# A change to a kernel

A Trainium2 kernel in raw Bass. Each change is traced through the code before it is run; then its result is given, and at the end why.

## The inputs

From the reference program:

~~~python
D_MODEL = 1024
BATCH = 1
SEQ = 256
DEPTH = 2
HEAD_DIM = 64
N_Q_HEADS = 8
N_KV_HEADS = 2
GQA_GROUP = N_Q_HEADS // N_KV_HEADS
WINDOW = 128
ROPE_THETA = 10000.0
RET_HEADS = 4
RET_QK_DIM = 128
RET_V_DIM = 2 * RET_QK_DIM
RET_CHUNK = 128
RET_THETA = 10000.0
D_FF = 4 * D_MODEL
EPS = 1e-6
ATT_Q = N_Q_HEADS * HEAD_DIM
ATT_KV = N_KV_HEADS * HEAD_DIM
RET_QK = RET_HEADS * RET_QK_DIM
RET_V = RET_HEADS * RET_V_DIM
SPLIT_SIZES = (ATT_Q, ATT_KV, ATT_KV, RET_QK, RET_QK, RET_V, RET_V, D_MODEL, D_MODEL)
W_IN = sum(SPLIT_SIZES)
SPLIT_POINTS = tuple(int(v) for v in np.cumsum(SPLIT_SIZES)[:-1])
ATT_WIDTH = D_MODEL // 2
HEAD_DIM_2 = 128
ATT_HEADS = ATT_WIDTH // HEAD_DIM_2
ROT_DIM = HEAD_DIM_2 // 4
ROPE_THETA_2 = 500000.0
MOBA_BLOCK = 256
MOBA_TOPK = 3
Q_CHUNK = 128
POOL_WIDTH = D_MODEL // 2
POOL_WINDOWS = (2, 4, 8, 16)
POOL_GROUPS = len(POOL_WINDOWS)
POOL_GROUP_W = POOL_WIDTH // POOL_GROUPS
EVEN_IN = 4 * ATT_WIDTH + 2 * POOL_WIDTH
S5_STATE = 64
def setup_inputs(seed=0):
    out = dict(first_inputs(seed))
    for name, value in second_inputs(seed + 1).items():
        if name != "x":
            out[name + "_2"] = value
    return out
def setup_inputs(seed=0):
    import zlib
    import numpy as np
    out = dict(_drawn_inputs(seed))
    spreads = {}
    factors = {'o_lam_re_2': 8.0,
     'o_b_re_2': 2.979,
     'o_b_im_2': 3.315,
     'o_c_re_2': 2.919,
     'o_c_im_2': 3.127,
     'o_glu_b_2': 8.0,
     'o_ln_b_2': 8.0}
    for name, (base, spread) in spreads.items():
        noise = np.random.default_rng([zlib.crc32(name.encode()), seed]).standard_normal(out[name].shape)
        drawn = base * np.exp(spread * noise) if base else spread * noise
        out[name] = jnp.asarray(drawn.astype(out[name].dtype))
    for name, factor in factors.items():
        out[name] = (out[name] * factor).astype(out[name].dtype)
    return out
~~~

## The kernel

This version passes the check below. Parts that the changes do not touch are left out, as marked.

~~~python
from contextlib import ExitStack
import concourse.bass as bass
import numpy as np
from concourse import mybir
F32 = mybir.dt.float32
F32R = mybir.dt.float32r
ALU = mybir.AluOpType
ACT = mybir.ActivationFunctionType
AX_X = mybir.AxisListType.X
P = 128
D = 1024
SEQ = 256
DEPTH = 2
T = SEQ // P
KD = D // P
COLS = 512
KP = 4
EPS = 1e-6
FF = 4 * D
F_GROUPS = FF // COLS
HEAD = 64
Q_HEADS = 8
KV_HEADS = 2
PAIRS = Q_HEADS // 2
RET_HEADS = 4
RET_QK = 128
RET_V = 256
ATT2_HEADS = 4
ROT2 = 32
POOL_WINDOWS = (2, 4, 8, 16)
POOL_PAD = 16
# ... lines 32 to 34 left out
CONV_K = 31
PE_CONV = 2
CHUNK = 11
CHUNKS = -(-PE_CONV * CONV_K // CHUNK)
HALF = 4
TWO_PI = 6.2831850
TO_TURNS = float(np.float32(1.0 / (2.0 * np.pi)))
ROUND = 12582912.0
NEG = -1e30
RQ, RK, AQ, AKV, RV0, RV1, RG0, RG1, GA0, GA1, GB0, GB1 = range(12)
W_IN_START = (768, 1280, 0, 512, 1792, 2304, 2816, 3328, 3840, 4352, 4864, 5376)
W_IN_GROUPS = len(W_IN_START)
AKV_WIDTH = 256
PIECE_A = 2 * W_IN_GROUPS
PIECE_B = PIECE_A + 2
PIECE_O = PIECE_B + 4
PIECE_MLP = PIECE_O + 4
UP_PIECE = [PIECE_MLP] + [PIECE_MLP + 4 * f - 2 for f in range(1, F_GROUPS)]
DOWN_PIECE = [PIECE_MLP + 4 + 4 * f for f in range(F_GROUPS - 1)] + [PIECE_MLP + 4 * F_GROUPS - 2]
ARENA = 19968
PIECES = PIECE_MLP + 4 * F_GROUPS
USE_YA = W_IN_GROUPS
USE_YB = USE_YA + 2
USE_O = USE_YB + 2
USE_UP = USE_O + 2
USES = USE_UP + F_GROUPS
E_PIECE = DEPTH * PIECES
E_OUT_PIECE = E_PIECE + 12
O_PIECE = E_OUT_PIECE + 4
GLU_PIECE = O_PIECE + 10
PW_PIECE = GLU_PIECE + 2
O_OUT_PIECE = PW_PIECE + 1
ALL_PIECES = O_OUT_PIECE + 4
E_USE = DEPTH * USES
E_OUT_USE = E_USE + 6
O_USE = E_OUT_USE + 2
GLU_USE = O_USE + 5
PW_USE = GLU_USE + 2
O_OUT_USE = PW_USE + 1
SU, CA, CB, GC, GD = range(5)
O_START = (0, 1024, 1536, 512, 2048)
NORMS = 2 * DEPTH + 5
POOL_PIECES = (O_OUT_PIECE, O_OUT_PIECE + 1)
RAW_RING = 2
SPLIT_RING = 3
AHEAD = 2
V_MIX, V_MLP, V_PRE, V_LRE, V_LIM, V_PSC, V_D, V_GLUB, V_LNG, V_LNB, V_ROWS = (
    0, 16, 32, 48, 64, 80, 84, 88, 96, 100, 104)
KEPT_TABLES = ("ident", "minus_half", "odd_group_row", "odd_group_state")
# ... lines 84 to 88 left out
    def by_tile(a):
        return np.concatenate([a[t * P:(t + 1) * P] for t in range(T)], axis=1)
# ... lines 91 to 104 left out
    before = np.where(part[None, :] > part[:, None], 0.0, NEG)
# ... lines 106 to 110 left out
    first = np.arange(POOL_PAD)
# ... lines 112 to 116 left out
    at, where = 0, {}
# ... lines 118 to 122 left out
def build_program(nc, ins, consts, where, out):
    ctx = ExitStack()
    with ctx:
        def sb(name, shape, dt=F32):
            return ctx.enter_context(nc.sbuf_tensor(name, shape, dt))
        def sem(name):
            return ctx.enter_context(nc.semaphore(name))
        const = sb("const", [P, consts.shape[1]])
        def tab(name):
            a, b = where[name]
            return const[:, a:b]
        ident = tab("ident")
        FIRST_TABLES = where[KEPT_TABLES[-1]][1]
        conv_diag = const[:, FIRST_TABLES:FIRST_TABLES + 2 * CHUNK * P].rearrange("p (k c) -> p k c", c=P)
        raw = sb("raw", [P, RAW_RING, KP, COLS])
        w_hi = sb("w_hi", [P, SPLIT_RING, KP, COLS], F32R)
        w_lo = sb("w_lo", [P, SPLIT_RING, KP, COLS], F32R)
# ... lines 140 to 144 left out
        uT_hi = sb("uT_hi", [P, KD, SEQ], F32R)
        uT_lo = sb("uT_lo", [P, KD, SEQ], F32R)
# ... lines 147 to 186 left out
        def area(start, *shape):
            n = int(np.prod(shape))
            assert start + n <= ARENA, (start, shape)
            v = arena[:, start:start + n]
            if len(shape) == 2:
                return v.rearrange("p (a b) -> p a b", a=shape[0])
            if len(shape) == 3:
                return v.rearrange("p (a b c) -> p a b c", a=shape[0], b=shape[1])
            return v
# ... lines 196 to 219 left out
        PW = POOL_PAD + SEQ
# ... lines 221 to 242 left out
        g_post = [area(10240, D), area(0, D)]
# ... lines 244 to 251 left out
        CW = CONV_K - 1 + SEQ
# ... lines 253 to 257 left out
        bank = ctx.enter_context(nc.psum_tensor("bank", [P, 8, 512], F32))
        OUT = [bank[:, 0, :], bank[:, 1, :]]
        TURN = [bank[:, i, :] for i in (3, 4, 6, 7)]
        ROWS_T = [bank[:, i, :] for i in (6, 7, 3, 4)]
        ACC = [[bank[:, 2, :], bank[:, 3, :]], [bank[:, 4, :], bank[:, 5, :]]]
# ... lines 263 to 270 left out
        gpost_landed = [sem(f"gpost_landed{i}") for i in range(DEPTH)]
# ... lines 272 to 274 left out
        hi_ready = sem("hi_ready")
        lo_ready = sem("lo_ready")
# ... lines 277 to 289 left out
        turned_hi = sem("turned_hi")
        turned_lo = sem("turned_lo")
# ... lines 292 to 374 left out
        states_ready = sem("states_ready")
# ... lines 376 to 384 left out
            def __init__(self, eng, s):
                self.eng, self.sem, self.n = eng, s, 0
            def mark(self, ins):
                self.n += 1
                ins.then_inc(self.sem, 1)
            def settle(self):
                self.eng.wait_ge(self.sem, self.n)
            def link(self, ins):
                self.mark(ins)
                self.settle()
        def w_in_piece(l, g, half):
            n = AKV_WIDTH if g == AKV else COLS
            w = ins["w_in"][l].rearrange("(k p) n -> p k n", p=P)
            return w[:, half * KP:half * KP + KP, W_IN_START[g]:W_IN_START[g] + n]
        def square_piece(w, c, half):
            return w.rearrange("(k p) n -> p k n", p=P)[:, half * KP:half * KP + KP, c * COLS:(c + 1) * COLS]
# ... lines 401 to 415 left out
        def stat_count(n, t):
            return T * (n if n <= 2 * DEPTH else n - 1) + t + 1
        def piece_split(eng, p):
            if p in POOL_PIECES:
                eng.wait_ge(lo_pool_ready, POOL_PIECES.index(p) + 1)
            else:
                eng.wait_ge(lo_ready, p + 1 - sum(i < p for i in POOL_PIECES))
        def whole(eng, n, t):
            if t == 0:
                eng.wait_ge(out0_done, n + 1)
            else:
                eng.wait_ge(piece_used, last_piece(n) + 1)
# ... lines 428 to 473 left out
        def _(sp):
            for t in range(T):
                sp.dma_start(x[:, t, :], ins["x"][0, t * P:(t + 1) * P, :]).then_inc(x_landed[t], 16)
            n = [0]
            def small_inputs():
                def vector_rows(at, v):
                    v = v.rearrange("(r c) -> r c", c=P)
                    sp.dma_start(rows[at:at + v.shape[0], :], v).then_inc(rows_landed, 16)
                vector_rows(V_MLP, ins["g_mlp"].rearrange("l d -> (l d)"))
                vector_rows(V_PRE, ins["pre_norm_g_2"].rearrange("l d -> (l d)"))
# ... lines 484 to 490 left out
                sp.dma_start(conv_rows[0:CONV_K * HALF, :],
                             ins["o_dw_2"].rearrange("a k (j c) -> (a k j) c", c=P)).then_inc(rows_landed, 16)
                sp.dma_start(log_dt[:, :], ins["o_log_dt_2"].rearrange("a (s g) -> (a s) g", g=2)).then_inc(ldt_landed, 16)
                sp.dma_start(sink[:, :, :].rearrange("p l h -> p (l h)"),
                             ins["sinks"].rearrange("l h -> (l h)").partition_broadcast(P)).then_inc(sink_landed, 16)
            def load(piece):
                if n[0] == RAW_RING:
                    small_inputs()
                if n[0] == 2 * RAW_RING:
                    sp.dma_start(const[:, FIRST_TABLES:], consts[:, FIRST_TABLES:]).then_inc(const_landed, 16)
                slot = n[0] % RAW_RING
                if n[0] >= RAW_RING:
                    piece_split(sp, n[0] - RAW_RING)
                sp.dma_start(raw[:, slot, :, 0:piece.shape[2]], piece).then_inc(raw_landed[slot], 16)
                n[0] += 1
            for l in range(DEPTH):
# ... lines 507 to 515 left out
                for f in range(-2, F_GROUPS):
                    if l == DEPTH - 1 and f == 0:
                        for t in range(T):
                            sp.wait_ge(out_free[t], l * USES + USE_UP)
                        sp.dma_start(g_final, ins["g_final"].partition_broadcast(P)).then_inc(gfinal_landed, 16)
                        for b, w in enumerate(("o_b_re_2", "o_b_im_2")):
                            sp.dma_start(b_in[:, b, :, :], ins[w][0].rearrange("(s g) p i -> (g p) s i", g=2)).then_inc(s5_landed, 16)
                        for b, w in enumerate(("o_c_re_2", "o_c_im_2")):
                            sp.dma_start(c_in[:, b, :, :], ins[w][0].rearrange("(j g) o p -> (g o) j p", g=8)).then_inc(s5_landed, 16)
                    if f >= 0:
                        for c in range(2):
# ... lines 527 to 531 left out
            for g in range(6):
                for half in range(2):
                    load(square_piece(ins["e_w_in_2"][0], (0, 1, 2, 4, 5, 3)[g], half))
                if g == 0:
                    sp.wait_ge(piece_used, E_PIECE)
                    sp.dma_start(pool_w[:, :, :], ins["e_pool_w_2"][0].rearrange("g c d -> c g d")).then_inc(poolw_landed, 16)
            for c in range(2):
                for half in (1, 0):
                    load(square_piece(ins["e_w_out_2"][0], c, half))
            sp.wait_ge(pv2_done, 2)
            sp.dma_start(g_post[0], ins["post_norm_g_2"][0].partition_broadcast(P)).then_inc(gpost_landed[0], 16)
            for g in range(5):
                for half in range(2):
                    load(square_piece(ins["o_w_in_2"][0], O_START[g] // COLS, half))
            for c in range(2):
                load(square_piece(ins["o_glu_w_2"][0], c, 0))
            load(square_piece(ins["o_pw_2"][0], 0, 0))
            for c in range(2):
                for half in range(2):
                    load(square_piece(ins["o_w_out_2"][0], c, half))
            assert n[0] == ALL_PIECES
            sp.wait_ge(states_ready, HALF)
            sp.dma_start(g_post[1], ins["post_norm_g_2"][1].partition_broadcast(P)).then_inc(gpost_landed[1], 16)
            for t in range(T):
                sp.wait_ge(x_final, t + 1)
                sp.dma_start(out[0, t * P:(t + 1) * P, :], x[:, t, :]).then_inc(stored, 16)
            sp.wait_ge(stored, 16 * T)
        @block.tensor
        def _(pe):
            def piece_ready(p):
                piece_split(pe, p)
            def out_ready(n, t):
                if n > 0:
                    pe.wait_ge(out_free[t], n)
            def three(dst, a_hi, a_lo, b_hi, b_lo, start, stop, shared=False):
                pe.matmul(dst, a_hi, b_hi, start=start, stop=False, skip_group_check=shared)
                pe.matmul(dst, a_hi, b_lo, start=False, stop=False, skip_group_check=shared)
                return pe.matmul(dst, a_lo, b_hi, start=False, stop=stop, skip_group_check=shared)
            def tokens_out(n, p0, pieces, in_hi, in_lo, width=COLS, turn=None, halves=(0, 1), rows_ready=None):
                for i in range(pieces):
                    p = p0 + i
                    piece_ready(p)
                    if rows_ready is not None:
                        pe.wait_ge(cat_lo, rows_ready[i])
                    s = p % SPLIT_RING
                    for t in range(T):
                        if i == 0:
                            out_ready(n, t)
                        for kk in range(KP):
                            k = halves[i] * KP + kk
                            if turn is not None and t == 0 and k % 2 == 0:
                                pe.wait_ge(turned_lo, 4 * turn + k // 2 + 1)
                            at = slice(t * P, (t + 1) * P)
                            last = three(OUT[t][:, 0:width], in_hi[:, k, at], in_lo[:, k, at],
                                         w_hi[:, s, kk, 0:width], w_lo[:, s, kk, 0:width],
                                         start=(i == 0 and kk == 0), stop=(i == pieces - 1 and kk == KP - 1))
                        if t == 0 and i == pieces - 1:
                            last.then_inc(out0_done, 1)
                    last.then_inc(piece_used, 1)
            def features_out(n, p0, pieces, in_hi, in_lo, turn=None, after=None):
                for i in range(pieces):
                    p = p0 + i
                    piece_ready(p)
                    s = p % SPLIT_RING
                    for j in range(HALF):
                        if i == 0 and j % 2 == 0:
                            out_ready(n, j // 2)
                        for kk in range(KP):
                            k = i * KP + kk
                            if turn is not None and j == 0 and k % 2 == 0:
                                pe.wait_ge(turned_lo, 4 * turn + k // 2 + 1)
                            at = slice(j * P, (j + 1) * P)
                            last = three(OUT[j // 2][:, (j % 2) * SEQ:(j % 2 + 1) * SEQ],
                                         w_hi[:, s, kk, at], w_lo[:, s, kk, at], in_hi[:, k, :], in_lo[:, k, :],
                                         start=(k == 0 and j % 2 == 0), stop=(k == pieces * KP - 1), shared=True)
                        if j == 1 and i == pieces - 1:
                            last.then_inc(out0_done, 1)
                    last.then_inc(piece_used, 1)
                    if after is not None:
                        after(i)
            def turn_rows(src, ready, need):
                for i in range(4):
                    for k in (2 * i, 2 * i + 1):
                        for t in range(T):
                            if k % 2 == 0:
                                pe.wait_ge(ready(t), need(t, i))
                            c = (k % 2) * SEQ + t * P
                            last = pe.transpose(ROWS_T[i][:, c:c + P], src[:, t, k * P:(k + 1) * P], ident)
                    last.then_inc(turned, 1)
            pe.wait_ge(ident_landed, 16)
            pe.wait_ge(mix_landed, 16)
            pe.transpose(bank[:, 5, 0:V_MLP], rows[0:V_MLP, :], ident[0:V_MLP, 0:V_MLP]).then_inc(vec_turned, 1)
            def turn_vectors():
                pe.wait_ge(rows_landed, 16 * 10)
                pe.wait_ge(vec_ready, 1)
                pe.transpose(bank[:, 5, 0:V_ROWS], rows[0:V_ROWS, :], ident[0:V_ROWS, 0:V_ROWS]).then_inc(vec_turned, 1)
                pe.transpose(bank[:, 2, 0:CONV_K * HALF], conv_rows[0:CONV_K * HALF, :],
                             ident[0:CONV_K * HALF, 0:CONV_K * HALF]).then_inc(vec_turned, 1)
                pe.wait_ge(dt_spread, 1)
                pe.transpose(bank[:, 4, 0:S5_TILES], dt_rows[:, :, :].rearrange("s g p -> s (g p)"),
                             ident[0:S5_TILES, 0:S5_TILES]).then_inc(vec_turned, 1)
            def window(l, g):
                if l == 0 and g == 1:
# ... lines 635 to 734 left out
            def mlp_up(l, f):
                features_out(l * USES + USE_UP + f, l * PIECES + UP_PIECE[f], 2, hT_hi, hT_lo,
                             turn=4 * l + 3 if f == 0 else None)
            def mlp_down(l, f):
                pe.wait_ge(up_lo, 2 * (l * F_GROUPS + f + 1))
                for c in range(2):
                    p = l * PIECES + DOWN_PIECE[f] + c
                    piece_ready(p)
                    s = p % SPLIT_RING
                    for t in range(T):
                        for j in range(HALF):
                            k = (f % 2) * HALF + j
                            at = slice(t * P, (t + 1) * P)
                            last = three(ACC[t][c], uT_hi[:, k, at], uT_lo[:, k, at], w_hi[:, s, j, :], w_lo[:, s, j, :],
                                         start=(f == 0 and j == 0), stop=(f == F_GROUPS - 1 and j == HALF - 1))
                    last.then_inc(piece_used, 1)
            for l in range(DEPTH):
                if l == 0:
                    turn_rows(x, lambda t: x_landed[t], lambda t, i: 16)
                else:
                    turn_rows(x, lambda t: x_mlp, lambda t, i: 4 * (l - 1) + 2 * (i // 2) + t + 1)
                for g in range(W_IN_GROUPS):
                    tokens_out(l * USES + g, l * PIECES + 2 * g, 2, hT_hi, hT_lo,
                               width=AKV_WIDTH if g == AKV else COLS, turn=4 * l if g == 0 else None)
                    window(l, g)
                pe.wait_ge(oT_lo, PAIRS * (l + 1))
# ... lines 761 to 771 left out
                mlp_up(l, 0)
                mlp_up(l, 1)
                for f in range(F_GROUPS):
                    mlp_down(l, f)
                    if f + 2 < F_GROUPS:
                        mlp_up(l, f + 2)
            turn_rows(h, lambda t: h_ready, lambda t, i: t + 1)
            for g in range(3):
                tokens_out(E_USE + g, E_PIECE + 2 * g, 2, hT_hi, hT_lo, turn=4 * DEPTH if g == 0 else None)
            pe.wait_ge(rope2_done, 2 * T)
            for i in range(4):
                for j in (2 * i, 2 * i + 1):
                    for t in range(T):
# ... lines 785 to 808 left out
            def values2():
                pe.wait_ge(probs2T_act, 2)
                pe.wait_ge(probs2T_dve, 2)
                for hd in range(ATT2_HEADS):
                    dst = TURN[hd // 2][:, (hd % 2) * SEQ:(hd % 2 + 1) * SEQ]
                    v_at = slice(hd * P, (hd + 1) * P)
                    pe.matmul(dst[:, 0:P], zv[:, 0, v_at], probs2T[:, hd, 0:P], start=True, stop=True)
                    pe.matmul(dst[:, P:SEQ], zv[:, 0, v_at], probs2T[:, hd, P:2 * P], start=True, stop=False)
                    last = pe.matmul(dst[:, P:SEQ], zv[:, 1, v_at], probs2T[:, hd, 2 * P:3 * P], start=False, stop=True)
                    if hd % 2:
                        last.then_inc(pv2_done, 1)
# ... lines 820 to 826 left out
                                        b_pad[:, b, 4 * j:4 * j + 4, :].rearrange("p s i -> p (s i)"), ident)
                last.then_inc(s5_turned, 1)
            for b in range(2):
                for j in range(HALF):
                    last = pe.transpose(bank[:, 6 + b, j * P:(j + 1) * P], c_pad[:, b, j, :], ident)
                last.then_inc(s5_turned, 1)
            pe.wait_ge(s5_mats, 3)
            turn_rows(h, lambda t: h_ready, lambda t, i: T + t + 1)
            def drive(j):
                if j == 0:
                    pe.wait_ge(s5_mats, 5)
                    for t in range(2):
                        pe.wait_ge(out_free[t], O_USE + SU + 1)
                else:
                    pe.wait_ge(drive_read, j)
                for q in range(4):
                    rows_q = slice(32 * q, 32 * q + 32)
                    for b in range(2):
                        last = pe.matmul(bank[:, 4 + q, b * SEQ:(b + 1) * SEQ], b_mat[rows_q, b, j, :], su[rows_q, j, :],
                                         start=True, stop=True)
                last.then_inc(drive_done, 1)
            def outputs(j):
                pe.wait_ge(states_ready, j + 1)
                if j:
                    pe.wait_ge(y_ready, j)
                for q in range(4):
                    dst = bank[32 * q:32 * q + 32, 2, 0:SEQ]
                    parts = (s5_x[j % 2][0], s5_o[1], s5_o[0], s5_x[j % 2][1])
                    for i, m in enumerate((0, 1, 2, 2)):
                        last = pe.matmul(dst, c_mat[:, m, j, 32 * q:32 * q + 32], parts[i][:, q, :],
                                         start=(i == 0), stop=(i == 3))
                last.then_inc(y_done, 1)
            def convolve(n0, n1):
                pe.wait_ge(conv_gated, 1)
                for n in range(n0, n1):
                    j, k = divmod(n, CONV_K)
                    chunk, i = divmod(n, CHUNK)
                    if i == 0 or n == n0:
                        pe.wait_ge(conv_diag_ready, chunk + 1)
                    mm = pe.matmul(bank[:, 3, j * SEQ:(j + 1) * SEQ], conv_diag[:, (chunk % 2) * CHUNK + i, :],
                                   conv_in[:, j, k:k + SEQ], start=(n == 0), stop=(k == CONV_K - 1), skip_group_check=True)
                    if i == CHUNK - 1 or n == PE_CONV * CONV_K - 1:
                        mm.then_inc(conv_used, 1)
            features_out(O_USE + SU, O_PIECE + 2 * SU, 2, hT_hi, hT_lo, turn=4 * DEPTH + 1)
            features_out(O_USE + CA, O_PIECE + 2 * CA, 2, hT_hi, hT_lo, after=lambda i: drive(0) if i == 0 else None)
# ... lines 872 to 900 left out
        def _(act):
            order = Order(act, act_order)
            copy = ACT.Copy
            def split(p):
                if p >= ALL_PIECES:
                    return
                n = AKV_WIDTH if p < DEPTH * PIECES and p % PIECES in (2 * AKV, 2 * AKV + 1) else COLS
                act.wait_ge(raw_landed[p % RAW_RING], 16 * (p // RAW_RING + 1))
                if p >= SPLIT_RING:
                    act.wait_ge(piece_used, p - SPLIT_RING + 1)
                act.activation(w_hi[:, p % SPLIT_RING, :, 0:n], raw[:, p % RAW_RING, :, 0:n], copy).then_inc(hi_ready, 1)
            def step(p):
                split(p + AHEAD)
            def evacuate(n, dst, func=copy, scale=None):
                for t in range(2):
                    whole(act, n, t)
                    d = dst(t)
                    act.activation(d, OUT[t][:, 0:int(np.prod(d.shape[1:]))] if len(d.shape) == 2 else
                                   OUT[t].rearrange("p (a b) -> p a b", b=d.shape[2]),
                                   func, scale=1.0 if scale is None else scale(t)).then_inc(out_free[t], 1)
            def squares(n, t, c):
                act.activation(h[:, t, c * COLS:(c + 1) * COLS], x[:, t, c * COLS:(c + 1) * COLS], ACT.Square,
                               accum_out=ssq[:, n, t, c:c + 1]).then_inc(sq_done[t], 1)
            def turn_hi(ph, gain=None, scale=1.0):
                for i in range(4):
                    act.wait_ge(turned, 4 * ph + i + 1)
                    if gain is None:
                        last = act.activation(hT_hi[:, 2 * i:2 * i + 2, :].rearrange("p k t -> p (k t)"), ROWS_T[i], copy, scale=scale)
                    else:
                        for k in (2 * i, 2 * i + 1):
                            last = act.activation(hT_hi[:, k, :], ROWS_T[i][:, (k % 2) * SEQ:(k % 2 + 1) * SEQ], copy,
                                                  scale=vec[:, gain + k:gain + k + 1])
                    last.then_inc(turned_hi, 1)
            act.dma_start(const[:, 0:FIRST_TABLES], consts[:, 0:FIRST_TABLES]).then_inc(ident_landed, 16)
            act.dma_start(rows[V_MIX:V_MLP, :], ins["g_mix"].rearrange("l (r c) -> (l r) c", c=P)).then_inc(mix_landed, 16)
            act.wait_ge(vec_turned, 1)
            act.activation(vec[:, 0:V_MLP], bank[:, 5, 0:V_MLP], copy).then_inc(vec_ready, 1)
            act.wait_ge(vec_ready, 1)
            split(0)
            turn_hi(0, gain=V_MIX)
            split(1)
            for t in range(T):
                act.wait_ge(x_landed[t], 16)
                for c in range(2):
                    squares(0, t, c)
            def vectors_turned():
                act.wait_ge(vec_turned, 4)
                act.activation(vec[:, V_MLP:], bank[:, 5, V_MLP:V_ROWS], copy).then_inc(vec_ready, 1)
                act.activation(conv_w[:, :, :].rearrange("p k j -> p (k j)"), bank[:, 2, 0:CONV_K * HALF], copy).then_inc(vec_ready, 1)
                act.activation(s5_dt[:, :], bank[:, 4, 0:S5_TILES], ACT.Exp).then_inc(vec_ready, 1)
                act.wait_ge(vec_ready, 4)
            def window(l, g):
# ... lines 953 to 975 left out
                if 7 <= g < 7 + PAIRS:
                    i = g - 7
                    act.wait_ge(pv_done, l * PAIRS + i + 1)
                    act.activation(uT_hi[:, i, :], bank[:, 3, 0:SEQ], copy).then_inc(oT_hi, 1)
                if 5 <= g < 5 + PAIRS:
                    n = l * PAIRS + g - 5
# ... lines 982 to 995 left out
            def group_out(l, g):
                n = l * USES + g
                def full(t):
                    return rstd[:, 2 * l, t:t + 1]
                def half(t):
                    return half_rstd[:, l, t:t + 1]
# ... lines 1002 to 1013 left out
                elif g in (RG0, RG1):
                    for t in range(T):
                        whole(act, n, t)
                        act.activation(rg_tanh[:, t, :], OUT[t], ACT.Tanh, scale=half(t)).then_inc(tanh_ready, 1)
                elif g in (GA0, GA1):
                    evacuate(n, lambda t: z_ga[:, t, (g - GA0) * COLS:(g - GA0 + 1) * COLS], ACT.Tanh, scale=half)
                else:
                    evacuate(n, lambda t: z_gb[:, t, (g - GB0) * COLS:(g - GB0 + 1) * COLS], ACT.Tanh, scale=half)
            def mlp_square(l, f):
                n = l * USES + USE_UP + f
                for b in range(2):
# ... lines 1025 to 1028 left out
                    if m >= 2:
                        act.wait_ge(up_lo, m - 1)
                    act.activation(relu_buf[:, b, :], OUT[b], ACT.Relu).then_inc(out_free[b], 1)
                    act.wait_ge(out_free[b], n + 1)
                    k = (f % 2) * HALF + 2 * b
# ... lines 1034 to 1115 left out
            def cat_upper(ready, count, dst, src):
                act.wait_ge(ready, count)
                act.activation(dst, src, copy).then_inc(cat_hi, 1)
# ... lines 1119 to 1124 left out
            def post_squares(norm, n, piece, late=()):
                for c in range(2):
                    for i in (2 * c, 2 * c + 1):
                        if piece + i + AHEAD not in late:
                            step(piece + i)
                    for t in range(T):
                        whole(act, n + c, t)
                        act.activation(sq_junk[:, 2 * t + c, :], OUT[t], ACT.Square,
                                       accum_out=ssq[:, norm, t, c:c + 1]).then_inc(sq_done[t], 1)
# ... lines 1134 to 1163 left out
            def conv_diagonals(chunk):
                act.wait_ge(conv_used, chunk - 1)
                for i in range(CHUNK):
                    j, k = divmod(chunk * CHUNK + i, CONV_K)
                    if j < PE_CONV:
                        last = act.activation(conv_diag[:, (chunk % 2) * CHUNK + i, :], ident, copy, scale=conv_w[:, k, j:j + 1])
                last.then_inc(conv_diag_ready, 1)
            def y_upper(j):
                act.wait_ge(y_ready, j + 1)
                act.activation(hT_hi[:, j, :], y_ssm[:, j, :], copy).then_inc(cat_hi, 1)
# ... lines 1174 to 1186 left out
            def glu_gate():
                for b in range(2):
                    whole(act, GLU_USE + 1, b)
                    for j in (2 * b, 2 * b + 1):
                        last = act.activation(glu_s[:, j, :], OUT[b][:, (j % 2) * SEQ:(j % 2 + 1) * SEQ], ACT.Sigmoid,
                                              bias=vec[:, V_GLUB + HALF + j:V_GLUB + HALF + j + 1])
                    last.then_inc(out_free[b], 1)
# ... lines 1194 to 1211 left out
        def _(dve):
            order = Order(dve, dve_order)
            def split(p):
                if p >= ALL_PIECES or p in POOL_PIECES:
                    return
                n = AKV_WIDTH if p < DEPTH * PIECES and p % PIECES in (2 * AKV, 2 * AKV + 1) else COLS
                s = p % SPLIT_RING
                dve.wait_ge(hi_ready, p + 1)
                dve.tensor_tensor(w_lo[:, s, :, 0:n], raw[:, p % RAW_RING, :, 0:n], w_hi[:, s, :, 0:n].bitcast(F32),
                                  ALU.subtract).then_inc(lo_ready, 1)
            def step(p):
                split(p + AHEAD)
            def row_mean(n, t):
                dve.wait_ge(sq_done[t], 2 * n + 2)
                at = mean[:, n, t:t + 1]
                order.link(dve.tensor_tensor(at, ssq[:, n, t, 0:1], ssq[:, n, t, 1:2], ALU.add))
                dve.tensor_scalar(at, at, 1.0 / D, EPS, ALU.mult, ALU.add).then_inc(mean_ready, 1)
            def row_scale(n, t):
                row_mean(n, t)
                dve.wait_ge(rstd_ready, stat_count(n, t))
            def norm(n):
                for t in range(T):
                    row_scale(n, t)
                    dve.tensor_scalar(h[:, t, :], x[:, t, :], rstd[:, n, t:t + 1], None, ALU.mult).then_inc(h_ready, 1)
            def turn_lo(ph, gain=None, scale=1.0):
                for i in range(4):
                    dve.wait_ge(turned_hi, 4 * ph + i + 1)
                    for k in (2 * i, 2 * i + 1):
                        last = dve.scalar_tensor_tensor(
                            out=hT_lo[:, k, :], in0=ROWS_T[i][:, (k % 2) * SEQ:(k % 2 + 1) * SEQ],
                            scalar=scale if gain is None else vec[:, gain + k:gain + k + 1],
                            in1=hT_hi[:, k, :].bitcast(F32), op0=ALU.mult, op1=ALU.subtract)
                    last.then_inc(turned_lo, 1)
            dve.wait_ge(vec_ready, 1)
            split(0)
            turn_lo(0, gain=V_MIX)
            split(1)
            dve.wait_ge(ldt_landed, 16)
            dve.tensor_copy(dt_rows[:, :, :], log_dt[:, :].unsqueeze(2).broadcast_to([S5_TILES, 2, S5_STATE]))\
               .then_inc(dt_spread, 1)
            def softmax(l, i):
                n = l * PAIRS + i
# ... lines 1254 to 1278 left out
            def retention_out(l, t):
                dve.wait_ge(ret_sq, 2 * l + t + 1)
                dve.tensor_scalar(ret_ms[:, t, :], ret_ss[:, t, :], 4.0 / RET_V, 4.0 * EPS, ALU.mult, ALU.add).then_inc(ret_mean, 1)
                dve.wait_ge(ret_scale, 2 * l + t + 1)
                for hd in range(RET_HEADS):
                    at = slice(hd * RET_V, (hd + 1) * RET_V)
                    src = bank[:, ((6, 7), (2, 5))[t][hd // 2], (hd % 2) * RET_V:(hd % 2 + 1) * RET_V]
                    last = dve.scalar_tensor_tensor(out=h[:, t, at], in0=src, scalar=ret_rstd[:, t, hd:hd + 1],
                                                    in1=z_rg[:, t, at], op0=ALU.mult, op1=ALU.mult)
                last.then_inc(r_ready, 1)
# ... lines 1289 to 1322 left out
            def gated(c, z, n):
                for t in range(T):
                    whole(dve, n, t)
                    at = slice(c * COLS, (c + 1) * COLS)
                    dve.scalar_tensor_tensor(out=z[:, t, at], in0=z[:, t, at], scalar=1.0, in1=OUT[t],
                                             op0=ALU.add, op1=ALU.mult).then_inc(out_free[t], 1)
            def mlp_square(l, f):
                n = l * USES + USE_UP + f
                for b in range(2):
                    m = 2 * (l * F_GROUPS + f) + b
                    dve.wait_ge(out_free[b], n + 1)
                    order.link(dve.tensor_tensor(sq_buf[:, b, :], relu_buf[:, b, :], relu_buf[:, b, :], ALU.mult))
                    dve.wait_ge(up_hi, m + 1)
                    k = (f % 2) * HALF + 2 * b
                    dve.tensor_tensor(uT_lo[:, k:k + 2, :].rearrange("p k t -> p (k t)"), sq_buf[:, b, :],
                                      uT_hi[:, k:k + 2, :].bitcast(F32).rearrange("p k t -> p (k t)"), ALU.subtract)\
                       .then_inc(up_lo, 1)
# ... lines 1340 to 1475 left out
            for hd in range(2, 4):
                dve.wait_ge(probs2_turned, hd + 1)
                dve.tensor_copy(probs2T[:, hd, :], TURN[hd][:, 0:384]).then_inc(probs2T_dve, 1)
            def cat_lower(count, dst, hi, src):
                dve.wait_ge(cat_hi, count)
                dve.tensor_tensor(dst, src, hi.bitcast(F32), ALU.subtract).then_inc(cat_lo, 1)
            for b in range(2):
                dve.wait_ge(pool_done, b + 1)
# ... lines 1484 to 1495 left out
                dve.wait_ge(pv2_done, 2)
                dve.wait_ge(out_free[b], E_USE + 6)
                dve.tensor_tensor(mix_tmp[:, 2 * b:2 * b + 2, :].rearrange("p k t -> p (k t)"), TURN[b],
                                  gate_a[:, 2 * b:2 * b + 2, :].rearrange("p k t -> p (k t)"), ALU.mult).then_inc(cat_tmp_ready, 1)
            for i in (0, 1):
                cat_lower(2 + i + 1, uT_lo[:, 2 * i:2 * i + 2, :], uT_hi[:, 2 * i:2 * i + 2, :], mix_tmp[:, 2 * i:2 * i + 2, :])
            def post_norm(n, i, use, piece, ready, late=()):
                dve.wait_ge(gpost_landed[i], 16)
                for c in range(2):
                    for k in (2 * c, 2 * c + 1):
                        if piece + k + AHEAD not in late:
                            step(piece + k)
                    at = slice(c * COLS, (c + 1) * COLS)
                    for t in range(T):
                        dve.wait_ge(sq_done[t], 2 * n + c + 1)
                        dve.tensor_tensor(h[:, t, at], OUT[t], g_post[i][:, at], ALU.mult).then_inc(out_free[t], 1)
                        if c == 0:
                            continue
                        row_scale(n, t)
                        dve.wait_ge(out_free[t], use + 2)
                        dve.scalar_tensor_tensor(out=x[:, t, :], in0=h[:, t, :], scalar=rstd[:, n, t:t + 1], in1=x[:, t, :],
                                                 op0=ALU.mult, op1=ALU.add).then_inc(ready, 1)
            post_norm(2 * DEPTH + 2, 0, E_OUT_USE, E_OUT_PIECE, post_ready)
            norm(2 * DEPTH + 3)
# ... lines 1520 to 1524 left out
            def gate_conv():
                for b in range(2):
                    dve.wait_ge(out_free[b], O_USE + CB + 1)
                c_at = conv_in[:, :, CONV_K - 1:CW]
                dve.tensor_tensor(c_at, c_at, gate_d[:, :, :], ALU.mult).then_inc(conv_gated, 1)
# ... lines 1530 to 1545 left out
            def scan(j):
                for q in range(4):
                    decay = s5_small[:, 2, 4 * j + q:4 * j + q + 1].broadcast_to([P, SEQ])
                    for v in s5_x[j % 2]:
                        last = dve.tensor_tensor_scan(v[:, q, :], decay, v[:, q, :], 0.0, ALU.mult, ALU.add)
                last.then_inc(scans_done, 1)
            def convolve(k0, k1):
                blocks = HALF - PE_CONV
                for k in range(k0, k1):
# ... lines 1555 to 1571 left out
            def outputs(j):
                dve.wait_ge(y_done, j + 1)
                dve.scalar_tensor_tensor(out=y_ssm[:, j, :], in0=su[:, j, :], scalar=vec[:, V_D + j:V_D + j + 1],
                                         in1=bank[:, 2, 0:SEQ], op0=ALU.mult, op1=ALU.add).then_inc(y_ready, 1)
# ... lines 1576 to 1644 left out
            def inverse_root(dst, src, n, done):
                pool.tensor_tensor(dst, src, tab("minus_half")[:, 0:n], ALU.pow).then_inc(done, 1)
            def row_scale(n):
                for t in range(T):
                    pool.wait_ge(mean_ready, stat_count(n, t))
                    if n == 2 * DEPTH:
                        inverse_root(rstd[:, n:n + 2, t], mean[:, n:n + 2, t], 2, rstd_ready)
                    else:
                        inverse_root(rstd[:, n, t:t + 1], mean[:, n, t:t + 1], 1, rstd_ready)
            def turns_left(v):
                order.link(pool.tensor_scalar(s5_tmp, v, ROUND, -ROUND, ALU.add, ALU.add))
                order.link(pool.tensor_tensor(v, v, s5_tmp, ALU.subtract))
# ... lines 1657 to 1731 left out
            def conv_diagonals():
                pool.wait_ge(scores2_read, ATT2_HEADS)
                for chunk in range(2):
                    at = slice(chunk * CHUNK, (chunk + 1) * CHUNK)
                    pool.tensor_tensor(conv_diag[:, at, :], ident.unsqueeze(1).broadcast_to([P, CHUNK, P]),
                                       conv_w[:, at, 0].unsqueeze(2).broadcast_to([P, CHUNK, P]), ALU.mult)\
                        .then_inc(conv_diag_ready, 1)
# ... lines 1739 to 1789 left out
OUT_SHAPE = (1, SEQ, D)
def kernel(**inputs):
# ... lines 1792 to 1794 left out
    arrays, ins = {}, {}
    for name in inputs:
        a = np.ascontiguousarray(inputs[name])
        arrays[f"in_{name}"] = a
        ins[name] = nc.dram_tensor(f"in_{name}", a.shape, mybir.dt.from_np(a.dtype), kind="ExternalInput").ap()
    tables, where = shape_constants()
    arrays["shape_tables"] = tables
    consts = nc.dram_tensor("shape_tables", tables.shape, F32, kind="ExternalInput").ap()
    out = nc.dram_tensor("out_0", OUT_SHAPE, F32, kind="ExternalOutput").ap()
# ... lines 1804 to 1807 left out
~~~

## The check

Each version is built for the chip and then run in the instruction-level simulator with its race detector on. The run must end, and the outputs must be finite and agree with the reference within bounds. A version can fail by a data race, a semaphore race, a deadlock, NaN or inf, wrong values, a read of memory that it has not written, or a refusal by the build. The simulator fills memory that was never written with NaN and refuses most reads of bytes that still belong to an earlier tile.

## Change 1, to the kernel above

~~~diff
--- before.py
+++ after.py
@@ -549,9 +549,10 @@
             for c in range(2):
                 for half in range(2):
                     load(square_piece(ins["o_w_out_2"][0], c, half))
+                if c == 0:
+                    sp.wait_ge(states_ready, HALF)
+                    sp.dma_start(g_post[1], ins["post_norm_g_2"][1].partition_broadcast(P)).then_inc(gpost_landed[1], 16)
             assert n[0] == ALL_PIECES
-            sp.wait_ge(states_ready, HALF)
-            sp.dma_start(g_post[1], ins["post_norm_g_2"][1].partition_broadcast(P)).then_inc(gpost_landed[1], 16)
             for t in range(T):
                 sp.wait_ge(x_final, t + 1)
                 sp.dma_start(out[0, t * P:(t + 1) * P, :], x[:, t, :]).then_inc(stored, 16)
@@ -563,10 +564,32 @@
             def out_ready(n, t):
                 if n > 0:
                     pe.wait_ge(out_free[t], n)
-            def three(dst, a_hi, a_lo, b_hi, b_lo, start, stop, shared=False):
-                pe.matmul(dst, a_hi, b_hi, start=start, stop=False, skip_group_check=shared)
-                pe.matmul(dst, a_hi, b_lo, start=False, stop=False, skip_group_check=shared)
-                return pe.matmul(dst, a_lo, b_hi, start=False, stop=stop, skip_group_check=shared)
+            def products(parts, start, stop, shared=False, rows_hi=None, rows_lo=None):
+                for i, (dst, a_hi, a_lo, b_hi, b_lo, rows_moving) in enumerate(parts):
+                    first, last_one = start and i == 0, stop and i == len(parts) - 1
+                    if rows_hi is not None:
+                        rows_hi(i)
+                    pe.matmul(dst, a_hi, b_hi, start=first, stop=False, skip_group_check=shared)
+                    if rows_lo is None:
+                        pe.matmul(dst, a_hi, b_lo, start=False, stop=False, skip_group_check=shared)
+                        mm = pe.matmul(dst, a_lo, b_hi, start=False, stop=last_one, skip_group_check=shared)
+                    elif rows_moving:
+                        pe.matmul(dst, a_lo, b_hi, start=False, stop=False, skip_group_check=shared)
+                    else:
+                        pe.matmul(dst, a_hi, b_lo, start=False, stop=False, skip_group_check=shared)
+                if rows_lo is not None:
+                    for i, (dst, a_hi, a_lo, b_hi, b_lo, rows_moving) in enumerate(parts):
+                        rows_lo(i)
+                        last_one = stop and i == len(parts) - 1
+                        if rows_moving:
+                            mm = pe.matmul(dst, a_hi, b_lo, start=False, stop=last_one, skip_group_check=shared)
+                        else:
+                            mm = pe.matmul(dst, a_lo, b_hi, start=False, stop=last_one, skip_group_check=shared)
+                return mm
+            def rows_turned(turn, k0):
+                def wait(ready):
+                    return lambda i: pe.wait_ge(ready, 4 * turn + (k0 + i) // 2 + 1) if i % 2 == 0 else None
+                return {"rows_hi": wait(turned_hi), "rows_lo": wait(turned_lo)}
             def tokens_out(n, p0, pieces, in_hi, in_lo, width=COLS, turn=None, halves=(0, 1), rows_ready=None):
                 for i in range(pieces):
                     p = p0 + i
@@ -577,14 +600,12 @@
                     for t in range(T):
                         if i == 0:
                             out_ready(n, t)
-                        for kk in range(KP):
-                            k = halves[i] * KP + kk
-                            if turn is not None and t == 0 and k % 2 == 0:
-                                pe.wait_ge(turned_lo, 4 * turn + k // 2 + 1)
-                            at = slice(t * P, (t + 1) * P)
-                            last = three(OUT[t][:, 0:width], in_hi[:, k, at], in_lo[:, k, at],
-                                         w_hi[:, s, kk, 0:width], w_lo[:, s, kk, 0:width],
-                                         start=(i == 0 and kk == 0), stop=(i == pieces - 1 and kk == KP - 1))
+                        at = slice(t * P, (t + 1) * P)
+                        k0 = halves[i] * KP
+                        parts = [(OUT[t][:, 0:width], in_hi[:, k0 + kk, at], in_lo[:, k0 + kk, at],
+                                  w_hi[:, s, kk, 0:width], w_lo[:, s, kk, 0:width], False) for kk in range(KP)]
+                        waits = rows_turned(turn, k0) if turn is not None and t == 0 else {}
+                        last = products(parts, i == 0, i == pieces - 1, **waits)
                         if t == 0 and i == pieces - 1:
                             last.then_inc(out0_done, 1)
                     last.then_inc(piece_used, 1)
@@ -596,19 +617,20 @@
                     for j in range(HALF):
                         if i == 0 and j % 2 == 0:
                             out_ready(n, j // 2)
-                        for kk in range(KP):
-                            k = i * KP + kk
-                            if turn is not None and j == 0 and k % 2 == 0:
-                                pe.wait_ge(turned_lo, 4 * turn + k // 2 + 1)
-                            at = slice(j * P, (j + 1) * P)
-                            last = three(OUT[j // 2][:, (j % 2) * SEQ:(j % 2 + 1) * SEQ],
-                                         w_hi[:, s, kk, at], w_lo[:, s, kk, at], in_hi[:, k, :], in_lo[:, k, :],
-                                         start=(k == 0 and j % 2 == 0), stop=(k == pieces * KP - 1), shared=True)
+                        at = slice(j * P, (j + 1) * P)
+                        dst = OUT[j // 2][:, (j % 2) * SEQ:(j % 2 + 1) * SEQ]
+                        parts = [(dst, w_hi[:, s, kk, at], w_lo[:, s, kk, at], in_hi[:, i * KP + kk, :],
+                                  in_lo[:, i * KP + kk, :], True) for kk in range(KP)]
+                        waits = rows_turned(turn, i * KP) if turn is not None and j == 0 else {}
+                        last = products(parts, i == 0 and j % 2 == 0, i == pieces - 1, shared=True, **waits)
                         if j == 1 and i == pieces - 1:
                             last.then_inc(out0_done, 1)
                     last.then_inc(piece_used, 1)
                     if after is not None:
                         after(i)
+            def keep_clock(b, n):
+                for _ in range(n):
+                    pe.matmul(bank[:, b, 0:P], ident, ident, start=True, stop=True)
             def turn_rows(src, ready, need):
                 for i in range(4):
                     for k in (2 * i, 2 * i + 1):
@@ -619,6 +641,7 @@
                             last = pe.transpose(ROWS_T[i][:, c:c + P], src[:, t, k * P:(k + 1) * P], ident)
                     last.then_inc(turned, 1)
             pe.wait_ge(ident_landed, 16)
+            keep_clock(2, 5)
             pe.wait_ge(mix_landed, 16)
             pe.transpose(bank[:, 5, 0:V_MLP], rows[0:V_MLP, :], ident[0:V_MLP, 0:V_MLP]).then_inc(vec_turned, 1)
             def turn_vectors():
@@ -742,15 +765,16 @@
                     piece_ready(p)
                     s = p % SPLIT_RING
                     for t in range(T):
-                        for j in range(HALF):
-                            k = (f % 2) * HALF + j
-                            at = slice(t * P, (t + 1) * P)
-                            last = three(ACC[t][c], uT_hi[:, k, at], uT_lo[:, k, at], w_hi[:, s, j, :], w_lo[:, s, j, :],
-                                         start=(f == 0 and j == 0), stop=(f == F_GROUPS - 1 and j == HALF - 1))
+                        at = slice(t * P, (t + 1) * P)
+                        k0 = (f % 2) * HALF
+                        parts = [(ACC[t][c], uT_hi[:, k0 + j, at], uT_lo[:, k0 + j, at], w_hi[:, s, j, :], w_lo[:, s, j, :], False)
+                                 for j in range(HALF)]
+                        last = products(parts, f == 0, f == F_GROUPS - 1)
                     last.then_inc(piece_used, 1)
             for l in range(DEPTH):
                 if l == 0:
                     turn_rows(x, lambda t: x_landed[t], lambda t, i: 16)
+                    keep_clock(2, 14)
                 else:
                     turn_rows(x, lambda t: x_mlp, lambda t, i: 4 * (l - 1) + 2 * (i // 2) + t + 1)
                 for g in range(W_IN_GROUPS):
@@ -775,6 +799,7 @@
                     mlp_down(l, f)
                     if f + 2 < F_GROUPS:
                         mlp_up(l, f + 2)
+            keep_clock(6, 24)
             turn_rows(h, lambda t: h_ready, lambda t, i: t + 1)
             for g in range(3):
                 tokens_out(E_USE + g, E_PIECE + 2 * g, 2, hT_hi, hT_lo, turn=4 * DEPTH if g == 0 else None)
@@ -830,6 +855,7 @@
                 for j in range(HALF):
                     last = pe.transpose(bank[:, 6 + b, j * P:(j + 1) * P], c_pad[:, b, j, :], ident)
                 last.then_inc(s5_turned, 1)
+            keep_clock(3, 20)
             pe.wait_ge(s5_mats, 3)
             turn_rows(h, lambda t: h_ready, lambda t, i: T + t + 1)
             def drive(j):
@@ -921,8 +947,8 @@
             def squares(n, t, c):
                 act.activation(h[:, t, c * COLS:(c + 1) * COLS], x[:, t, c * COLS:(c + 1) * COLS], ACT.Square,
                                accum_out=ssq[:, n, t, c:c + 1]).then_inc(sq_done[t], 1)
-            def turn_hi(ph, gain=None, scale=1.0):
-                for i in range(4):
+            def turn_hi(ph, gain=None, scale=1.0, banks=range(4)):
+                for i in banks:
                     act.wait_ge(turned, 4 * ph + i + 1)
                     if gain is None:
                         last = act.activation(hT_hi[:, 2 * i:2 * i + 2, :].rearrange("p k t -> p (k t)"), ROWS_T[i], copy, scale=scale)
@@ -936,8 +962,9 @@
             act.wait_ge(vec_turned, 1)
             act.activation(vec[:, 0:V_MLP], bank[:, 5, 0:V_MLP], copy).then_inc(vec_ready, 1)
             act.wait_ge(vec_ready, 1)
+            turn_hi(0, gain=V_MIX, banks=range(2))
             split(0)
-            turn_hi(0, gain=V_MIX)
+            turn_hi(0, gain=V_MIX, banks=range(2, 4))
             split(1)
             for t in range(T):
                 act.wait_ge(x_landed[t], 16)
@@ -1233,8 +1260,8 @@
                 for t in range(T):
                     row_scale(n, t)
                     dve.tensor_scalar(h[:, t, :], x[:, t, :], rstd[:, n, t:t + 1], None, ALU.mult).then_inc(h_ready, 1)
-            def turn_lo(ph, gain=None, scale=1.0):
-                for i in range(4):
+            def turn_lo(ph, gain=None, scale=1.0, banks=range(4)):
+                for i in banks:
                     dve.wait_ge(turned_hi, 4 * ph + i + 1)
                     for k in (2 * i, 2 * i + 1):
                         last = dve.scalar_tensor_tensor(
@@ -1243,8 +1270,9 @@
                             in1=hT_hi[:, k, :].bitcast(F32), op0=ALU.mult, op1=ALU.subtract)
                     last.then_inc(turned_lo, 1)
             dve.wait_ge(vec_ready, 1)
+            turn_lo(0, gain=V_MIX, banks=range(2))
             split(0)
-            turn_lo(0, gain=V_MIX)
+            turn_lo(0, gain=V_MIX, banks=range(2, 4))
             split(1)
             dve.wait_ge(ldt_landed, 16)
             dve.tensor_copy(dt_rows[:, :, :], log_dt[:, :].unsqueeze(2).broadcast_to([S5_TILES, 2, S5_STATE]))\
@@ -1499,12 +1527,15 @@
                                   gate_a[:, 2 * b:2 * b + 2, :].rearrange("p k t -> p (k t)"), ALU.mult).then_inc(cat_tmp_ready, 1)
             for i in (0, 1):
                 cat_lower(2 + i + 1, uT_lo[:, 2 * i:2 * i + 2, :], uT_hi[:, 2 * i:2 * i + 2, :], mix_tmp[:, 2 * i:2 * i + 2, :])
+            def step_unless(p, late):
+                if p + AHEAD not in late:
+                    step(p)
             def post_norm(n, i, use, piece, ready, late=()):
-                dve.wait_ge(gpost_landed[i], 16)
                 for c in range(2):
-                    for k in (2 * c, 2 * c + 1):
-                        if piece + k + AHEAD not in late:
-                            step(piece + k)
+                    for k in ((0,), (1, 2, 3))[c]:
+                        step_unless(piece + k, late)
+                    if c == 0:
+                        dve.wait_ge(gpost_landed[i], 16)
                     at = slice(c * COLS, (c + 1) * COLS)
                     for t in range(T):
                         dve.wait_ge(sq_done[t], 2 * n + c + 1)
~~~

### Trace

1. The hunks in order.
- SP: the `g_post[1]` load and its `states_ready` wait move between the two column halves of `o_w_out_2`.
- PE: `three` becomes `products`. `rows_turned` adds waits on `turned_hi` beside `turned_lo`.
- `tokens_out`, `features_out` and `mlp_down` call `products` on banks 0, 1 and ACC banks 2 to 5.
- `keep_clock(b, n)` is new, with calls (2,5), (2,14), (6,24) and (3,20). It writes columns 0 to 127 of its bank.
- ACT and DVE: `turn_hi` and `turn_lo` take `banks`, and `split(0)` moves between the two halves of phase 0.
- DVE `post_norm`: the steps per column go from (0,1),(2,3) to (0),(1,2,3). The `gpost_landed` wait follows the first step.

2. Algebra of `products`. Without `rows_lo`, each part gives hi·hi, hi·lo, lo·hi, as `three` did.
In `tokens_out`, a is rows and `rows_moving` is False. Pass one gives rows_hi·w_hi and rows_hi·w_lo; pass two gives `a_lo, b_hi`, rows_lo·w_hi.
In `features_out`, a is weights. Pass one gives w_hi·rows_hi and `a_lo, b_hi` = w_lo·rows_hi; pass two gives `a_hi, b_lo` = w_hi·rows_lo. Each product occurs once, and only the fp32 order changes.

3. Start and stop flags. `tokens_out`, piece 0, t=0: start on part 0 only. Piece 1: none. The final stop is on part 3 of the last pass.
`features_out`: start is `i == 0 and j % 2 == 0` and part 0, so j=0 clears bank 0 and j=2 clears bank 1. j=1 and j=3 begin on clear bits in other columns and overwrite. The Trainium skill (PSUM page) allows this: one first_mm per bank, disjoint columns. Piece 1 with j=0 has no start.
`mlp_down`: f=0 starts at j=0; f=7 stops at j=3. Identical to the old conditions.

4. Does PE read rows before they exist? For turn 0 and k0=0, `rows_hi(0)` waits `turned_hi` 1, `rows_hi(2)` waits 2, and `rows_lo` waits `turned_lo` 1 and 2. Piece 1 has k0=4, so the values are 3 and 4 on both. For turn 3 they are 13 to 16.
ACT increments once after writing k=2i and 2i+1, matching (k0+i)//2+1. Parts 1 and 3 fall under the wait of their even partner. t=1 and j≥1 come after all four waits for that piece's rows. DVE already waited on the same `turned_hi` numbers, so the counts hold. The hi rows have their own producing wait.

5. Could reading hi rows early collide with ROWS_T reads? PE writes banks 0 and 1 then, while ACT and DVE read 6, 7, 3, 4. `out_ready` still protects the outputs. A later turn cannot rewrite hT_hi ahead of PE's reads: `turned` comes from transposes issued after them, and the Trainium skill says matmuls complete in program order.

6. `keep_clock` operands: `ident` twice, fp32, [128,128], in SBUF, output fp32 128 columns in one bank. `pe.wait_ge(ident_landed, 16)` precedes the first call, and that DMA covers `const[:, 0:FIRST_TABLES]`, to which `ident` belongs. Legal and initialised.

7. Bank 2, calls of 5 and 14. The first stands before any transpose. The second follows `turn_rows(x)`, which uses 6, 7, 3, 4. The earlier vector transpose is in bank 5. The first printed reader of bank 2 is ACT's `conv_w` copy, behind `vec_turned` 4, incremented after PE's own transpose overwrites bank 2. No live data is there.

8. Bank 6, 24 matmuls after the MLP, now ahead of the `h_ready` wait. Is the last turn's bank 6 still being read? Its readers are `turn_hi` and `turn_lo` of phase 7. `mlp_up(1, 0)` has turn=7, so PE waited `turned_lo` 29 to 32. DVE's increment follows its read of ROWS_T, and DVE had waited for ACT's. MLP uses 0 to 5. `turn_rows(h)` then overwrites bank 6 on the same engine, and full columns are transposed before `turned`. Closed by the `turned_lo` waits.

9. Bank 3, 20 matmuls after the S5 transposes. `values2` put heads 0 and 1 in TURN[0], bank 3; DVE reads it into `mix_tmp`. Must that be finished? The E_OUT product must precede `turn_rows(h, ... T + t + 1)`, and its call can only be in the omitted lines before the S5 loop. It needs concatenated rows: `pe.wait_ge(cat_lo, rows_ready[i])`. The values `cat_lower` makes for `uT_lo` come after the `mix_tmp` reads.
The c transposes use banks 6 and 7. The b transposes' destination is omitted; were it bank 3, this call would destroy it. `drive` reads `b_mat` only after `s5_mats` 5, which does not settle the bank. No printed line shows bank 3 live here; this stays a residual risk.

10. Phase 0 reorder. PE's transposes of x depend on `x_landed`, `ident_landed`, `mix_landed`, not on a split. ACT does `turned` 1, 2, then split(0), then 3, 4. DVE needs `turned_hi` 1, 2, then `hi_ready` 1, then 3, 4. ACT supplies exactly that order. PE now waits `turned_hi` only after `piece_ready(0)`, with `lo_ready` 1 coming from DVE after `turned_lo` 2. No cycle. The sequence of `hi_ready` and `lo_ready` is still 0, 1.

11. `post_norm`, E_OUT piece p. DVE step 0 makes lo of p+2; then `gpost_landed`, then column 0 of both t. Could `sq_done` need lo of p+3? ACT first makes hi of p+2 and p+3. The raw load of p+3 needs lo of p+1, made before this function by `step(p-1)`. Hi of p+3 needs `piece_used` p+1, that is piece p, whose lo is older. PE column 0 needs p and p+1 only. So `sq_done` arrives.
Column 1: DVE steps 1, 2, 3 make lo of p+3, p+4, p+5. ACT's hi of p+4 needs raw p+4, which needs lo p+2: already done. Hi of p+5 needs raw p+5, which needs lo p+3: the first DVE action in column 1. It also needs `piece_used` p+3, that is piece p+2, whose lo exists and whose outputs DVE freed in column 0. All advance. The total and order of lo increments are unchanged.

12. Is `gpost_landed[0]` reachable? SP loads p+3 on lo p+1, then waits `pv2_done` 2, from PE before E_OUT. Yes.

13. SP near the end. q = O_OUT_PIECE. Loads q and q+1 wait on lo of q-2 and q-1. Then `states_ready` 4, the gain load, then q+2 and q+3 on `lo_pool_ready` 1 and 2. Does `states_ready` 4 depend on q+2? ACT and DVE split q+2 only through a step of q, which on ACT stands just before `post_squares` and on DVE is in `post_norm` for the last product. That product needs y of j=3, and `outputs(3)` itself waits `states_ready` 4. No cycle on the printed lines.

14. `g_post[1]` covers arena 0 to 1023. Formerly the DMA also followed `lo_pool_ready` 1 and 2; that incidental order is gone. The deliberate guard `states_ready` 4 still precedes the write. The pool splits produce w_lo, outside the arena. The remaining owners of arena 0 to 1023 lie in omitted lines, so no conflict can be shown.

15. The last DVE `post_norm`: q+3's lo now comes after column 0. PE column 0 needs q and q+1, from `lo_pool_ready`; ACT's hi of q+3 needs raw q+3 after `lo_pool_ready` 2. It advances. The `g_post[1]` read still follows `gpost_landed[1]`.

16. Weighing: arithmetic, flags, counts and progress all close. The riskiest new access is the bank 3 warm-up; its printed closure is the `cat_lo` wait, with the b transposes' bank unseen. Second is the earlier arena write, held by `sp.wait_ge(states_ready, HALF)`. The forecast is that the version passes.

Verdict before the run: it passes the check (chance of passing: 80 in 100).

### Result

The version passed the check.

## Why change 1 passed

A near version failed with a data race:

~~~text
RaceCondition: Single-core race (core 0)
WRITE(raw) without proper synchronization with prior op READ(raw) which is DVE instruction #620, but this WRITE is only synchronized with DVE instructions through #619. The current op is SDMA packets on HWDGE queue of SP (qSPDynamicHW) engines 0,1,2,3,4,5,6,7,8,9,10,11,12,13,14,15 (#171 on engine 0).
Prior Instruction I-9359 : DVE TensorTensor wait:S[hi_ready]>=148 out=[dt.float32r@w_lo_set:[[6144, 128], [1, 2048]]] in=[dt.float32@raw_set+2048:[[4096, 128], [1, 2048]], dt.float32@w_hi_set:[[6144, 128], [1, 2048]]] op=AluOpType.subtract  update:S[lo_ready]++1
[cut]
~~~

From that version to this one:

~~~diff
--- before.py
+++ after.py
@@ -1533,10 +1533,8 @@
             def post_norm(n, i, use, piece, ready, late=()):
                 for c in range(2):
-                    step_unless(piece + 2 * c, late)
+                    for k in ((0,), (1, 2, 3))[c]:
+                        step_unless(piece + k, late)
                     if c == 0:
                         dve.wait_ge(gpost_landed[i], 16)
-                    else:
-                        step_unless(piece + 1, late)
-                        step_unless(piece + 3, late)
                     at = slice(c * COLS, (c + 1) * COLS)
                     for t in range(T):
~~~

`lo_ready` is a bare count. `piece_split` waits for `p + 1` less the pool pieces below p, so DVE must split in ascending order. Hunk 13 keeps this with `for k in ((0,), (1, 2, 3))[c]:`. With `AHEAD` 2 and `E_OUT_PIECE` 144, the lower parts are made as 146, then 147, 148, 149. Only the place of the `gpost_landed` wait and of piece 147 changes.

The near version stepped `piece + 2 * c` first in each column and added pieces 1 and 3 afterwards. Its order was 146, 148, 147, 149. The increment for 148 brought `lo_ready` to 148 while 147 was still unread. SP's `load` of piece 149 reuses raw slot 1 and calls `piece_split(sp, 147)`, which waits for exactly 148.

The message fits. The DVE read waits `hi_ready` >= 148, which is piece 147, and reads `raw_set+2048`, slot 147 % 2 = 1. Its number is #620, while the write is ordered only through #619. By the adjacent `step_unless` calls, #619 is likely the split of 148. The message does not name the piece being loaded, so 149 is inferred from the ring.

The deciding rule comes from the code: the count stands for a piece number only while increments follow piece order. The message confirms the result of breaking it.

On a chip. No chip run of this version is shown, and a pass in the simulator leaves that open.

The trace in hindsight. The forecast was right. Step 11 decided it: it listed lo of p+2, then p+3, p+4, p+5, and stated that the total and order of increments are unchanged. It used this mainly to exclude a deadlock. It did not say that `piece_split` lets SP overwrite raw on the strength of that order, which is the risk the near run exposes.

Step 9 left the destination of the b transposes open, step 14 the other owners of the arena, and steps 13 and 15 lean on the unprinted last `post_norm` call. The pass settles these for the simulator's run only, and names no line that closes them. Step 16 ranked the bank 3 matmuls as riskiest, ahead of the split order.

To carry over. When a change moves split or release steps that share one counting semaphore, write out the piece order on the incrementing engine and check that every wait for p + 1 still implies piece p itself is done, since the buffer reload relies on it.
